# A change to a kernel

A Trainium2 kernel in raw Bass. Each change is traced through the code before it is run; then its result is given, and at the end why.

## The inputs

From the reference program:

~~~python
D_MODEL = 1024
BATCH = 1
SEQ = 1024
DEPTH = 1
CHUNK = 64
POOL_WIDTH = 1024
POOL_WINDOWS = (2, 4, 8, 16)
POOL_GROUPS = len(POOL_WINDOWS)
POOL_GROUP_WIDTH = POOL_WIDTH // POOL_GROUPS
HGRN_WIDTH = 1024
HGRN_EXPAND = 128
HGRN_HEADS = HGRN_WIDTH // HGRN_EXPAND
HGRN_HEAD_V = HGRN_WIDTH // HGRN_HEADS
MIX_WIDTH = POOL_WIDTH + HGRN_WIDTH
IN_WIDTH = 2 * POOL_WIDTH + 4 * HGRN_WIDTH
EPS = 1e-6
MIX_WIDTH_2 = D_MODEL
HEAD_DIM = 64
ATTN_WIDTH = MIX_WIDTH_2 // 2
ATTN_HEADS = ATTN_WIDTH // HEAD_DIM
SGU_WIDTH = MIX_WIDTH_2 - ATTN_WIDTH
SGU_GROUP_DIM = 64
SGU_GROUPS = SGU_WIDTH // SGU_GROUP_DIM
SGU_CHUNK = 128
DILATED_PATTERNS = ((128, 1), (512, 4), (2048, 16))
BLOCK_Q = 128
ROPE_THETA = 500000.0
ROT_DIM = HEAD_DIM // 4
ROT_HALF = ROT_DIM // 2
D_FF = ((8 * D_MODEL // 3 + 255) // 256) * 256
IN_PROJ_WIDTH = 3 * ATTN_WIDTH + 2 * SGU_WIDTH
RMS_EPS = 1e-6
LN_EPS = 1e-5
_drawn_inputs = setup_inputs
def setup_inputs(seed=0):
    out = dict(first_inputs(seed))
    for name, value in second_inputs(seed + 1).items():
        if name != "x":
            out[name + "_2"] = value
    return out
def setup_inputs(seed=0):
    import zlib
    import numpy as np
    out = dict(_drawn_inputs(seed))
    spreads = {}
    factors = {'ada_b': 3.178,
     'pool_scale': 12.975,
     'hgrn_norm_w': 10.055,
     'sgu_ln_gain_2': 6.401,
     'sgu_ln_bias_2': 35.819}
    for name, (base, spread) in spreads.items():
        noise = np.random.default_rng([zlib.crc32(name.encode()), seed]).standard_normal(out[name].shape)
        drawn = base * np.exp(spread * noise) if base else spread * noise
        out[name] = __import__('jax').numpy.asarray(drawn.astype(out[name].dtype))
    for name, factor in factors.items():
        out[name] = (out[name] * factor).astype(out[name].dtype)
    return out
~~~

## The kernel

This version passes the check below. Parts that the changes do not touch are left out, as marked.

~~~python
import math
from contextlib import ExitStack
import numpy as np
import concourse.bass as bass
import concourse.mybir as mybir
F32 = mybir.dt.float32
F32R = mybir.dt.float32r
I32 = mybir.dt.int32
ACT = mybir.ActivationFunctionType
ALU = mybir.AluOpType
AX = mybir.AxisListType
P = 128
D = 1024
S = 1024
KT = D // P
NT = S // P
HALF = 512
PAGE = 1024
HEADS = 8
SPANS = [64, 32, 16, 8, 4, 2, 1]
NL = len(SPANS)
# ... lines 22 to 24 left out
DH = 64
AH = 8
ATT = 512
ROT = 8
SGU_G = 8
D_FF = 2816
FT = D_FF // P
EPS = 1e-6
LN_EPS = 1e-5
# ... lines 34 to 37 left out
ROPE_STEPS = 17
NEG = -1e30
# ... lines 40 to 46 left out
U_HGRN = 0
U_POOL = U_HGRN + 4 * HEADS
U_OUT = U_POOL + 4 * GROUPS
U_IN2 = U_OUT + 16
U_OUT2 = U_IN2 + 20
U_GU = U_OUT2 + 8
# ... lines 53 to 60 stand in the diff
        def sb(name, shape, dt=F32):
            return ctx.enter_context(nc.sbuf_tensor(name, shape, dt))
        def sem(name):
            return ctx.enter_context(nc.semaphore(name))
        h_hi = sb("h_hi", [P, KT, S], F32R)
        h_lo = sb("h_lo", [P, KT, S], F32R)
        w_raw = sb("w_raw", [P, RAW, 1024])
        w_hi = sb("w_hi", [P, 2, 1024], F32R)
        w_lo = sb("w_lo", [P, 2, 1024], F32R)
        arena = sb("arena", [P, 27 * PAGE])
        ident = sb("ident", [P, P])
        ones = sb("ones", [P, P])
# ... lines 73 to 75 left out
        psum = ctx.enter_context(nc.psum_tensor("psum", [P, 8, HALF], F32))
        def page(i, n=1):
            return arena[:, i * PAGE:(i + n) * PAGE]
        def tiles(i, n=NT):
            return page(i, n).rearrange("p (t c) -> p t c", c=PAGE)
        def two_banks(slot):
            return psum[:, 2 * slot:2 * slot + 2, :].rearrange("p b n -> p (b n)")
        def col(name, i=0, n=1):
            return cols[:, VROW[name] + i:VROW[name] + i + n]
# ... lines 85 to 90 left out
        ss = st[:, 56:72]
        ms = st[:, 72:80]
        rstd = st[:, 80:88]
        end_decay = st[:, 88:96]
        mean = st[:, 96:104]
        neg_max = st[:, 104:112]
        r_den = st[:, 112:120]
        pos = st[:, 120:128]
        sums = st[:, 128:136]
        den_ = page(24)[:, 0:AH * NT]
        X0 = 0
        ADA = 8
        ACC = 17
        JUNK0 = 20
        ADAB = 21
        GATE_ROW = 26
# ... lines 107 to 113 stand in the diff
        RC = 20
        IDM = ident
# ... lines 116 to 119 left out
        vs_b, u_b, v_b, q_b, k_b = [page(4 * i, 4).rearrange("p (t c) -> p t c", c=ATT) for i in range(5)]
        SPAT, SPAT_T = 20, 21
        ROPE = page(22)
        ROPE_T = [page(23)[:, 0:512], page(23)[:, 512:1024], page(26)[:, 0:512]]
        JUNK3 = page(26)[:, 512:1024]
# ... lines 125 to 131 stand in the diff
        actp = [page(i) for i in range(FT)]
        y_half0 = page(22, 4).rearrange("p (t c) -> p t c", c=HALF)
        y_half1 = page(8, 4).rearrange("p (t c) -> p t c", c=HALF)
        x_mid = [nc.dram_tensor(f"x_mid{i}", [NT, P, D], F32, kind="Internal").ap() for i in range(2)]
        raw_in = [sem(f"raw_in{i}") for i in range(RAW)]
        w_rounded, w_ready, w_used = sem("w_rounded"), sem("w_ready"), sem("w_used")
# ... lines 138 to 146 left out
        sig_done, gsig_done, g_done, vt_done, q_done = (sem("sig_done"), sem("gsig_done"), sem("g_done"),
                                                        sem("vt_done"), sem("q_done"))
        f_done, k_done, fc_done, lf_done, b_done = (sem("f_done"), sem("k_done"), sem("fc_done"),
                                                    sem("lf_done"), sem("b_done"))
        eb_done, end_done, dk_done, ek_done, kdec_done, qe_done = (
            sem("eb_done"), sem("end_done"), sem("dk_done"), sem("ek_done"), sem("kdec_done"), sem("qe_done"))
        d_done, e_done, kl_done, lvl_done, task_full = (sem("d_done"), sem("e_done"), sem("kl_done"),
                                                        sem("lvl_done"), sem("task_full"))
        v_done, kd_done, diag_done, pick_done, s_done = (sem("v_done"), sem("kd_done"), sem("diag_done"),
                                                         sem("pick_done"), sem("s_done"))
        sq_done, ln_done, rs_done, o1_done, o_done = (sem("sq_done"), sem("ln_done"), sem("rs_done"),
                                                      sem("o1_done"), sem("o_done"))
# ... lines 159 to 164 left out
        in2_free, in2_full, lnrow_in, spat_in, bias_in, freq_in = (
            sem("in2_free"), sem("in2_full"), sem("lnrow_in"), sem("spat_in"), sem("bias_in"), sem("freq_in"))
        gelu_done, mean_done, var_done, lnorm = sem("gelu_done"), sem("mean_done"), sem("var_done"), sem("lnorm")
        tril_done, spat_full, spat_tr, sgu_full, sgu_done = (sem("tril_done"), sem("spat_full"), sem("spat_tr"),
                                                             sem("sgu_full"), sem("sgu_done"))
        rope_step, trig_done, rope_done = sem("rope_step"), sem("trig_done"), sem("rope_done")
        s_full, s_moved, max_done, p_done, pt_full, pt_done, pv_full, den_done, ao_done = (
            sem("s_full"), sem("s_moved"), sem("max_done"), sem("p_done"), sem("pt_full"), sem("pt_done"),
            sem("pv_full"), sem("den_done"), sem("ao_done"))
        gate_silu, act_done, out_sent, mixn_done = sem("gate_silu"), sem("act_done"), sem("out_sent"), sem("mixn_done")
        ln2_done = sem("ln2_done")
# ... lines 176 to 255 left out
        def _(pool):
# ... lines 257 to 273 left out
            for s in range(UNITS % 4):
# ... lines 275 to 292 stand in the diff
                wh = w_hi[:, c, kk * HALF:(kk + 1) * HALF]
                wl = w_lo[:, c, kk * HALF:(kk + 1) * HALF]
                pe.matmul(psum[:, t, :], xh, wh, start=start, stop=False)
# ... lines 296 to 327 left out
            V, KD, ATTN, SST = page(B_V), page(B_KD), page(B_ATT), page(B_S)
            def z_unit(u, j, out):
                pe.wait_ge(w_ready, u + 1)
# ... lines 331 to 413 stand in the diff
                pe.wait_ge(pw_in, 32)
                pw = page(PW[g // 2])[:, (g % 2) * HALF:(g % 2 + 1) * HALF].rearrange("p (c d) -> p c d", c=2)
                for dt in range(2):
                    if g:
                        pe.wait_ge(pmix_done, 2 * g + dt - 1)
                    else:
                        pe.wait_ge(o1_done if dt == 0 else ln_done, HEADS)
                    for half in range(2):
                        for c in range(2):
                            mm = pe.matmul(psum[:, 4 + 2 * dt + half, :], pw[:, c, dt * P:(dt + 1) * P],
# ... lines 424 to 438 stand in the diff
                pool_mix(g - 1)
            pool_mix(GROUPS - 1)
            def ring_unit(u, j, s0, start, last, e, n):
                pe.wait_ge(w_ready, u + 1)
                c, slot = u_par(u, j), j_par(j)
# ... lines 444 to 478 left out
            def tm_block(u, first, on_last, free):
                for j in range(4):
                    pe.wait_ge(w_ready, u + (j + 1))
                    for kk in range(2):
                        k = 2 * j + kk
                        for t in range(NT):
                            if k == 0 and free is not None:
                                free(t)
                            mm = tm_rows(j % 2, kk, k, t, k == 0, k == KT - 1)
# ... lines 488 to 491 left out
            with pe.Fori(1, 5) as b:
                tm_block(4 * b + U_IN2, False, in2_full, lambda t: pe.wait_ge(in2_free, 8 * b + (t - 7)))
            pe.wait_ge(in2_free, 40)
            pe.wait_ge(tril_done, 1)
# ... lines 496 to 513 stand in the diff
                    pe.wait_ge(s_moved, n - 1)
                po = DH * (h % 2)
                for c0 in range(0, (i + 1) * P, HALF):
                    c1 = min(c0 + HALF, (i + 1) * P)
                    o = two_banks(n % 2)[:, c0:c1]
                    qh, ql = [x[po:po + DH, h // 2, i * P:(i + 1) * P] for x in (h_hi, h_lo)]
                    kh, kl = [x[po:po + DH, 4 + h // 2, c0:c1] for x in (h_hi, h_lo)]
# ... lines 521 to 524 left out
            def p_t(n):
# ... lines 526 to 528 left out
                for j in range(n // AH + 1):
                    mm = pe.transpose(blocks128(two_banks(2), j), blocks128(probs[n % 4], j), ident[:])
                mm.then_inc(pt_full, 1)
# ... lines 532 to 542 stand in the diff
                if n < N:
                    qk(n)
                if 0 <= n - 2 < N:
# ... lines 546 to 551 stand in the diff
            pe.wait_ge(lo_done, 32)
# ... lines 553 to 573 left out
        def _(act):
# ... lines 575 to 588 left out
            def root(m):
                act.wait_ge(ms_done, m + 1)
                A(ms, ms, ACT.Sqrt).then_inc(sqrt_done, 1)
# ... lines 592 to 600 left out
            for t in range(NT):
# ... lines 602 to 604 left out
                A(page(JUNK0), tiles(X0)[:, t, :], ACT.Square, accum_out=ss[:, t:t + 1]).then_inc(ss_done, 1)
            root(0)
            act.wait_ge(mod_done, 2)
            take_hi(0, lambda k: mul_a[:, k:k + 1], lambda k: mod[:, k:k + 1])
# ... lines 609 to 615 stand in the diff
                    act.wait_ge(fc_done, it)
                A(page(B_SIG), two_banks(0), ACT.Sigmoid).then_inc(sig_done, 1)
                act.wait_ge(w_used, z0 + 2)
# ... lines 619 to 630 left out
            def take_v(it, z0):
                act.wait_ge(w_used, z0 + 3)
                copy(vt, two_banks(0)).then_inc(vt_done, 1)
            def back_a(h):
                act.wait_ge(b_done, h + 1)
# ... lines 636 to 644 stand in the diff
            def back_b(h):
# ... lines 646 to 655 stand in the diff
                return arena[:, bass.ds((MIX + 8 + it) * PAGE, PAGE)]
            front(0, 0)
            A(mix_slot(0), two_banks(1), ACT.Sigmoid).then_inc(gsig_done, 1)
# ... lines 659 to 728 left out
            act.dma_start(LN_ROWS[:, 0:512], ap["sgu_ln_gain_2"][0].partition_broadcast(P)).then_inc(lnrow_in, 16)
            act.dma_start(LN_ROWS[:, 512:1024], ap["sgu_ln_bias_2"][0].partition_broadcast(P)).then_inc(lnrow_in, 16)
# ... lines 731 to 767 stand in the diff
                    w = (n // AH + 1) * P
                    act.wait_ge(max_done, n + 1)
                    A(probs[n % 4][:, 0:w], probs[n % 4][:, 0:w], ACT.Exp, bias=neg_max[:, n % 8:n % 8 + 1],
# ... lines 771 to 778 stand in the diff
            root(4)
            root(5)
# ... lines 781 to 804 left out
        def _(dve):
            TT, TS, STT = dve.tensor_tensor, dve.tensor_scalar, dve.scalar_tensor_tensor
            def stats(m, src, width, eps):
                TS(ms, src, 1.0 / width, eps, ALU.mult, ALU.add).then_inc(ms_done, 1)
                dve.wait_ge(sqrt_done, m + 1)
                dve.reciprocal(rstd, ms).then_inc(rstd_done, 1)
                dve.wait_ge(rstd_done, m + 1)
# ... lines 812 to 862 left out
            TT(gate_row, two_banks(0), page(NPOST), ALU.mult).then_inc(mod_done, 1)
            take_lo(0, lambda k: mul_a[:, k:k + 1], lambda k: mod[:, k:k + 1])
            sig, kk_, bb, qq, qe = page(B_SIG), page(B_K), page(B_B), page(B_Q), page(B_QE)
            b_chunks = bb.rearrange("p (c t) -> p c t", t=P)
            def gate_g(it):
# ... lines 868 to 877 stand in the diff
                dve.wait_ge(lf_done, it + 1)
                for c in range(NT):
                    x = dve.tensor_tensor_scan(b_chunks[:, c, :], ones[:], b_chunks[:, c, :], 0.0, ALU.mult, ALU.add)
                x.then_inc(b_done, 1)
                dve.wait_ge(b_done, it + 1)
                kdt = page(B_KDT)
                TT(kdt.rearrange("p (c t) -> p c t", t=P), b_chunks[:, :, P - 1:P].to_broadcast([P, NT, P]), b_chunks, ALU.subtract).then_inc(dk_done, 1)
                dve.wait_ge(ek_done, it + 1)
                TT(kdt, kdt, kk_, ALU.mult).then_inc(kdec_done, 1)
            def halves(x, w):
# ... lines 888 to 984 stand in the diff
                m = mixp[2 * g + j]
                TT(m, m, two_banks(1), ALU.mult).then_inc(pg_done, 1)
# ... lines 987 to 1008 left out
            def pool_out(g):
                for dt in range(2):
                    dve.wait_ge(pm_full, 2 * g + dt + 1)
                    dve.wait_ge(pg_done, 2 * g + dt + 1)
# ... lines 1013 to 1022 stand in the diff
                pool_gate(g, 0)
                pool_gate(g, 1)
# ... lines 1025 to 1094 left out
            def wrapped(x):
# ... lines 1096 to 1098 left out
                rstep(TT(x, x, wrap, ALU.add))
                rstep(TS(x, x, PI_IN, -PI_IN, ALU.min, ALU.max))
            wrapped(ang)
# ... lines 1102 to 1120 stand in the diff
                        dve.wait_ge(in2_full, 7 * b + t + 1)
                    else:
                        dve.wait_ge(w_used, U_IN2 + 4 * b + 4)
                    if scale is None:
# ... lines 1125 to 1138 stand in the diff
                rstep(TT(tmp[0], tmp[0], tmp[1], ALU.subtract))
                rstep(TT(tmp[1], x2, cos4, ALU.mult))
                rstep(TT(tmp[2], x1, sin4, ALU.mult))
# ... lines 1142 to 1160 stand in the diff
                dve.wait_ge(s_full, n + 1)
                if n >= 4:
                    dve.wait_ge(pt_full, n - 3)
# ... lines 1164 to 1172 stand in the diff
                for t in range(NT):
                    TS(x[:, t, :], x[:, t, :], rstd[:, t:t + 1], None, ALU.mult).then_inc(mixn_done, 1)
# ... lines 1175 to 1203 left out
    bias = np.where(n > 0, np.log(np.maximum(n, 1)), NEG).astype(np.float32)
# ... lines 1205 to 1232 left out
~~~

## The check

Each version is built for the chip and then run in the instruction-level simulator with its race detector on. The run must end, and the outputs must be finite and agree with the reference within bounds. A version can fail by a data race, a semaphore race, a deadlock, NaN or inf, wrong values, a read of memory that it has not written, or a refusal by the build. The simulator fills memory that was never written with NaN and refuses most reads of bytes that still belong to an earlier tile. The race detector takes semaphore waits and drains, with what follows from them, as order. Queue order serves between TensorE's matmuls and transposes, except in the row-tile case below; on another engine it does not order a compute instruction's write after an earlier compute instruction's read, whatever the distance. It also counts as data races, when nothing orders them, two engines on one PSUM bank and 32-partition quadrant, reads included; two matmuls from different row tiles of one tiling mode into one bank and quadrant; and two Pool instructions in which different Q7 cores both read or both write the same 16 partitions, the cores being counted from each operand's start partition. A wait on an engine's compute instruction covers its earlier compute instructions. Most reads of SBUF or PSUM bytes last written under another tensor's name are refused, padding included.

## Change 1, to the kernel above

~~~diff
--- before.py
+++ after.py
@@ -53,8 +53,12 @@
 U_DOWN = U_GU + 2 * FT
 UNITS = U_DOWN + FT
 RAW = 4
+TASKS = 13
+SPAN_TASK = [4, 5, 6, 8, 9, 10, 11]
+SPAN_SLOT = [3, 2, 3, 3, 2, 3, 2]
+TASK_U, TASK_O, TASK_MS = 7, 12, 13
 C_U, C_G, C_Q, C_F, C_V, C_GH = 0, 8, 16, 24, 32, 40
-IN2_BLOCKS = [4, 3, 2, 0, 1]
+IN2_BLOCKS = [0, 1, 2, 3, 4]
 def program(nc, ap):
     ctx = ExitStack()
     with ctx:
@@ -107,7 +111,8 @@
         NPOST = 25
         MIX = 0
         B_SIG, B_K, B_B, B_Q, B_QE, B_VT, B_V, B_KDT, B_KD, B_ATT = range(16, 26)
-        B_S, B_D, B_KL, B_QL = 2, 3, 5, 7
+        B_SQ = 7
+        B_S, B_D, B_KL = 2, (3, 4, 7), 5
         U_PAGES = [(16, 21), (17, 18)]
         S_A, S_B = 22, 24
         PW = [23, 19]
@@ -125,7 +130,7 @@
         LN_ROWS = page(24)
         BIAS = page(25)
         probs = [page(16 + i) for i in range(4)]
-        probs_t = [page(0 + i) for i in range(2)]
+        probs_t = [page(22 + i) for i in range(2)]
         att_o = q_b
         POST_ROW = page(24)
         ROW_F = page(26)
@@ -275,18 +280,20 @@
                 split(UNITS // 4, s, False)
         @block.tensor
         def _(pe):
+            def fm_half(c, out, half):
+                o = out[:, half * HALF:(half + 1) * HALF]
+                for k in range(KT):
+                    wh = w_hi[:, c, k * P:(k + 1) * P]
+                    wl = w_lo[:, c, k * P:(k + 1) * P]
+                    xh = h_hi[:, k, half * HALF:(half + 1) * HALF]
+                    xl = h_lo[:, k, half * HALF:(half + 1) * HALF]
+                    pe.matmul(o, wh, xh, start=(k == 0), stop=False)
+                    pe.matmul(o, wh, xl, start=False, stop=False)
+                    mm = pe.matmul(o, wl, xh, start=False, stop=(k == KT - 1))
+                return mm
             def fm_unit(c, out):
-                for half in range(2):
-                    o = out[:, half * HALF:(half + 1) * HALF]
-                    for k in range(KT):
-                        wh = w_hi[:, c, k * P:(k + 1) * P]
-                        wl = w_lo[:, c, k * P:(k + 1) * P]
-                        xh = h_hi[:, k, half * HALF:(half + 1) * HALF]
-                        xl = h_lo[:, k, half * HALF:(half + 1) * HALF]
-                        pe.matmul(o, wh, xh, start=(k == 0), stop=False)
-                        pe.matmul(o, wh, xl, start=False, stop=False)
-                        mm = pe.matmul(o, wl, xh, start=False, stop=(k == KT - 1))
-                return mm
+                fm_half(c, out, 0)
+                return fm_half(c, out, 1)
             def tm_rows(c, kk, k, t, start, stop):
                 xh = h_hi[:, k, t * P:(t + 1) * P]
                 xl = h_lo[:, k, t * P:(t + 1) * P]
@@ -331,83 +338,97 @@
                 fm_unit(j % 2, out).then_inc(w_used, 1)
             def blocks128(x, i):
                 return x[:, i * P:(i + 1) * P]
-            def hgrn_a(h):
+            def task_t0(h):
                 pe.wait_ge(vt_done, h + 1)
-                pe.wait_ge(qe_done, h + 1)
+                pe.wait_ge(eb_done, h + 1)
                 for i in range(NT):
                     mm = pe.transpose(blocks128(two_banks(2), i), blocks128(page(B_VT), i), ident[:])
                 mm.then_inc(task_full, 1)
-            def hgrn_b(h):
+            def task_t1(h):
                 pe.wait_ge(kdec_done, h + 1)
-                pe.wait_ge(eb_done, h + 1)
+                pe.wait_ge(qe_done, h + 1)
                 for i in range(NT):
                     mm = pe.transpose(blocks128(two_banks(3), i), blocks128(page(B_KDT), i), ident[:])
                 mm.then_inc(task_full, 1)
+            def task_diag(h):
                 pe.wait_ge(v_done, h + 1)
                 pe.wait_ge(q_done, h + 1)
                 pe.wait_ge(k_done, h + 1)
                 for i in range(NT):
                     mm = pe.matmul(blocks128(two_banks(2), i), blocks128(page(B_K), i), blocks128(page(B_Q), i), start=True, stop=True)
                 mm.then_inc(task_full, 1)
+            def task_span(h, j):
+                taken = [(kd_done, h + 1), (diag_done, h + 1), (pick_done, NL * h + 1), (pick_done, NL * h + 3),
+                         (s_done, (NT - 1) * h + NT - 1), (pick_done, NL * h + 4), (pick_done, NL * h + 5)][j]
+                pe.wait_ge(*taken)
+                pe.wait_ge(lvl_done, NL * h + j + 1)
+                for i in range(NT):
+                    mm = pe.matmul(blocks128(two_banks(SPAN_SLOT[j]), i), blocks128(page(B_KL + j % 2), i),
+                                   blocks128(page(B_D[j % 3]), i), start=True, stop=True)
+                mm.then_inc(task_full, 1)
+            def task_u(h):
+                pe.wait_ge(pick_done, NL * h + 2)
                 pe.wait_ge(kd_done, h + 1)
-                levels(h, 0, 3)
-            def levels(h, j0, slot):
-                for j in (j0, j0 + 1):
-                    if j >= NL:
-                        continue
-                    pe.wait_ge(lvl_done, NL * h + j + 1)
-                    kl, ql = page(B_KL + j % 2), page(B_QL)[:, (j % 2) * HALF:(j % 2 + 1) * HALF]
-                    for i in range(NT):
-                        mm = pe.matmul(psum[:, 2 * slot + j - j0, i * 64:(i + 1) * 64], blocks128(kl, i),
-                                       ql[:, i * 64:(i + 1) * 64], start=True, stop=True)
+                for i in range(NT - 1):
+                    mm = pe.matmul(blocks128(two_banks(2), i), blocks128(KD, i), blocks128(V, i), start=True, stop=True)
                 mm.then_inc(task_full, 1)
-            def hgrn_c(h):
-                pe.wait_ge(diag_done, h + 1)
-                levels(h, 2, 2)
-                pe.wait_ge(pick_done, NL * h + 2)
-                levels(h, 4, 3)
-                pe.wait_ge(pick_done, NL * h + 4)
-                levels(h, 6, 2)
-                pe.wait_ge(pick_done, NL * h + 6)
-                for i in range(NT - 1):
-                    mm = pe.matmul(blocks128(two_banks(3), i), blocks128(KD, i), blocks128(V, i), start=True, stop=True)
-                mm.then_inc(task_full, 1)
-            def hgrn_d(h):
+            def task_o(h):
                 pe.wait_ge(pick_done, NL * h + NL)
                 pe.wait_ge(s_done, (NT - 1) * h + NT - 1)
                 pe.wait_ge(qe_done, h + 1)
                 for i in range(NT):
-                    mm = pe.matmul(blocks128(two_banks(2), i), blocks128(V, i), blocks128(ATTN, i), start=True, stop=(i == 0))
+                    mm = pe.matmul(blocks128(two_banks(3), i), blocks128(V, i), blocks128(ATTN, i), start=True, stop=(i == 0))
                     if i:
-                        mm = pe.matmul(blocks128(two_banks(2), i), blocks128(SST, i - 1), blocks128(page(B_QE), i), start=False, stop=True)
+                        mm = pe.matmul(blocks128(two_banks(3), i), blocks128(SST, i - 1), blocks128(page(B_QE), i), start=False, stop=True)
                 mm.then_inc(task_full, 1)
+            def task_ms(h):
                 pe.wait_ge(sq_done, h + 1)
                 for half in range(2):
-                    mm = pe.matmul(psum[:, 6 + half, :], ones[:], page(B_QL)[:, half * HALF:(half + 1) * HALF], start=True, stop=True)
+                    mm = pe.matmul(psum[:, 4 + half, :], ones[:], page(B_SQ)[:, half * HALF:(half + 1) * HALF], start=True, stop=True)
                 mm.then_inc(task_full, 1)
+            def head(h, z):
+                z(0, 0)
+                task_t0(h)
+                task_t1(h)
+                z(0, 1)
+                task_diag(h)
+                task_span(h, 0)
+                z(1, 0)
+                task_span(h, 1)
+                z(1, 1)
+                task_span(h, 2)
+                task_u(h)
+                z(2, 0)
+                task_span(h, 3)
+                z(2, 1)
+                task_span(h, 4)
+                z(3, 0)
+                task_span(h, 5)
+                z(3, 1)
+                task_span(h, 6)
+                task_o(h)
+                task_ms(h)
             for j in range(4):
                 if j >= 2:
                     pe.wait_ge(sig_done, 1)
                     pe.wait_ge(g_done, 1)
                 z_unit(j, j, two_banks(j % 2))
             with pe.Fori(1, HEADS) as it:
-                pe.wait_ge(vt_done, it)
-                z_unit(4 * it, 0, two_banks(0))
-                hgrn_a(it - 1)
-                pe.wait_ge(q_done, it)
-                z_unit(4 * it + 1, 1, two_banks(1))
-                hgrn_b(it - 1)
-                pe.wait_ge(sig_done, it + 1)
-                z_unit(4 * it + 2, 0, two_banks(0))
-                hgrn_c(it - 1)
-                pe.wait_ge(g_done, it + 1)
-                z_unit(4 * it + 3, 1, two_banks(1))
-                hgrn_d(it - 1)
-            def pool_unit(g, j):
+                def z_half(j, half):
+                    if half == 0:
+                        pe.wait_ge((vt_done, q_done, sig_done, g_done)[j], it + j // 2)
+                        pe.wait_ge(w_ready, 4 * it + (j + 1))
+                    mm = fm_half(j % 2, two_banks(j % 2), half)
+                    if half:
+                        mm.then_inc(w_used, 1)
+                head(it - 1, z_half)
+            def pool_slot(g, j):
                 if j % 2 == 0:
                     pe.wait_ge(pu_done, 2 * g + j // 2) if g or j else pe.wait_ge(vt_done, HEADS)
                 else:
                     pe.wait_ge(pg_done, 2 * g + j // 2) if g or j > 1 else pe.wait_ge(q_done, HEADS)
+            def pool_unit(g, j):
+                pool_slot(g, j)
                 z_unit(U_POOL + 4 * g + j, j, two_banks(j % 2))
             def pool_mix(g):
                 pe.wait_ge(pd_done, 2 * g + 2)
@@ -424,15 +445,14 @@
                                            page(U_PAGES[g % 2][c])[:, half * HALF:(half + 1) * HALF],
                                            start=(c == 0), stop=(c == 1))
                     mm.then_inc(pm_full, 1)
-            h = HEADS - 1
-            pool_unit(0, 0)
-            hgrn_a(h)
-            pool_unit(0, 1)
-            hgrn_b(h)
-            pool_unit(0, 2)
-            hgrn_c(h)
-            pool_unit(0, 3)
-            hgrn_d(h)
+            def pool_half(j, half):
+                if half == 0:
+                    pool_slot(0, j)
+                    pe.wait_ge(w_ready, U_POOL + j + 1)
+                mm = fm_half(j % 2, two_banks(j % 2), half)
+                if half:
+                    mm.then_inc(w_used, 1)
+            head(HEADS - 1, pool_half)
             for g in range(1, GROUPS):
                 for j in range(4):
                     pool_unit(g, j)
@@ -496,18 +516,11 @@
             for g in range(SGU_G):
                 mm = pe.transpose(blocks128(two_banks(0), g), blocks128(page(SPAT), g), ident[:])
             mm.then_inc(spat_full, 1)
-            pe.wait_ge(spat_tr, 1)
-            pe.wait_ge(ln2_done, 1)
-            for g in range(SGU_G):
-                if g >= 2:
-                    pe.wait_ge(sgu_done, g - 1)
-                pe.matmul(psum[:, 2 + g % 2, :], blocks128(page(SPAT_T), g), vs_b[:, :, g * DH:(g + 1) * DH],
-                          start=True, stop=True).then_inc(sgu_full, 1)
             pe.wait_ge(rope_done, 2)
             transposes(2, lambda t, k: (q_b, k_b)[k // 4][:, t, (k % 4) * P:(k % 4 + 1) * P])
             pe.wait_ge(hi_done, 24)
             pe.wait_ge(lo_done, 24)
-            pe.wait_ge(sgu_done, 8)
+            pe.wait_ge(spat_tr, 1)
             def qk(n):
                 i, h = n // AH, n % AH
                 if n >= 2:
@@ -532,11 +545,11 @@
             def pv(n):
                 i, h = n // AH, n % AH
                 pe.wait_ge(pt_done, n + 1)
-                if i >= 2:
-                    pe.wait_ge(ao_done, i - 1)
+                if n >= AH:
+                    pe.wait_ge(ao_done, (n - AH) // 4 + 1)
                 for j in range(i + 1):
-                    mm = pe.matmul(psum[:, 6 + i % 2, h * DH:(h + 1) * DH], blocks128(probs_t[n % 2], j),
-                                   v_b[:, j, h * DH:(h + 1) * DH], start=(j == 0), stop=(j == i))
+                    mm = pe.matmul(two_banks(3)[:, h * P:(h + 1) * P], blocks128(probs_t[n % 2], j),
+                                   v_b[:, j, (h // 2) * P:(h // 2 + 1) * P], start=(j == 0), stop=(j == i))
                 mm.then_inc(pv_full, 1)
             N = AH * NT
             for n in range(N + 3):
@@ -546,6 +559,13 @@
                     p_t(n - 2)
                 if 0 <= n - 3 < N:
                     pv(n - 3)
+            pe.wait_ge(ln2_done, 1)
+            pe.wait_ge(s_moved, N)
+            for g in range(SGU_G):
+                if g >= 2:
+                    pe.wait_ge(sgu_done, g - 1)
+                pe.matmul(psum[:, 2 + g % 2, :], blocks128(page(SPAT_T), g), vs_b[:, :, g * DH:(g + 1) * DH],
+                          start=True, stop=True).then_inc(sgu_full, 1)
             pe.wait_ge(mixn_done, 2 * NT)
             transposes(3, lambda t, k: (att_o, u_b)[k // 4][:, t, (k % 4) * P:(k % 4 + 1) * P])
             pe.wait_ge(hi_done, 32)
@@ -609,7 +629,7 @@
             bB, qe, vt = page(B_B), page(B_QE), page(B_VT)
             def span_exp(h, j):
                 act.wait_ge(d_done, NL * h + j + 1)
-                A(page(B_D + j % 2), page(B_D + j % 2), ACT.Exp).then_inc(e_done, 1)
+                A(page(B_D[j % 3]), page(B_D[j % 3]), ACT.Exp).then_inc(e_done, 1)
             def front(it, z0):
                 act.wait_ge(w_used, z0 + 1)
                 if not (type(it) is int and it == 0):
@@ -636,9 +656,9 @@
                 A(qe, bB, ACT.Exp).then_inc(eb_done, 1)
                 span_exp(h, 0)
                 span_exp(h, 1)
-                act.wait_ge(task_full, 10 * h + 1)
+                act.wait_ge(task_full, TASKS * h + 1)
                 copy(page(B_V), two_banks(2)).then_inc(v_done, 1)
-                act.wait_ge(task_full, 10 * h + 2)
+                act.wait_ge(task_full, TASKS * h + 2)
                 copy(page(B_KD), two_banks(3)).then_inc(kd_done, 1)
                 span_exp(h, 2)
                 span_exp(h, 3)
@@ -646,10 +666,10 @@
                 for j in range(4, NL):
                     span_exp(h, j)
             def back_c(h):
-                act.wait_ge(task_full, 10 * h + 9)
-                A(page(B_QL), two_banks(2), ACT.Square).then_inc(sq_done, 1)
-                act.wait_ge(task_full, 10 * h + 10)
-                A(page(B_KL), two_banks(3), ACT.Ln, scale=1.0 / P, bias=EPS).then_inc(ln_done, 1)
+                act.wait_ge(task_full, TASKS * h + TASK_O)
+                A(page(B_SQ), two_banks(3), ACT.Square).then_inc(sq_done, 1)
+                act.wait_ge(task_full, TASKS * h + TASK_MS)
+                A(page(B_KL), two_banks(2), ACT.Ln, scale=1.0 / P, bias=EPS).then_inc(ln_done, 1)
                 act.wait_ge(ln_done, h + 1)
                 A(page(B_KL), page(B_KL), ACT.Exp, scale=-0.5).then_inc(rs_done, 1)
             def mix_slot(it):
@@ -731,37 +751,36 @@
             act.dma_start(page(SPAT).rearrange("p (g j) -> p g j", g=SGU_G), ap["sgu_w_spatial_2"][0].rearrange("g i j -> i g j")).then_inc(spat_in, 16)
             act.dma_start(page(25)[:, 0:P], ap["k_tril"]).then_inc(spat_in, 16)
             act.dma_start(ROPE[:, 320:328], ap["k_inv_freq"]).then_inc(freq_in, 16)
+            act.wait_ge(rope_step, ROPE_STEPS)
+            A(ROPE[:, 0:64], ROPE[:, 0:64], ACT.Sin).then_inc(trig_done, 1)
+            A(ROPE[:, 64:128], ROPE[:, 64:128], ACT.Sin).then_inc(trig_done, 1)
+            act.wait_ge(tril_done, 1)
+            act.dma_start(BIAS, ap["k_bias"]).then_inc(bias_in, 16)
             act.wait_ge(spilled[0], 16 * NT)
-            for b, dst in enumerate((vs_b, u_b)):
+            for b, dst in ((3, u_b), (4, vs_b)):
                 for t in range(NT):
                     if t < NT - 1:
                         act.wait_ge(in2_full, 7 * b + t + 1)
                     else:
                         act.wait_ge(w_used, U_IN2 + 4 * b + 4)
-                    kw = {"accum_out": sums[:, t:t + 1]} if b == 0 else {}
+                    kw = {"accum_out": sums[:, t:t + 1]} if b == 4 else {}
                     A(dst[:, t, :], psum[:, t, :], ACT.Gelu, **kw).then_inc(in2_free, 1)
-            act.wait_ge(mean_done, 1)
-            for t in range(NT):
-                if t:
-                    act.wait_ge(var_done, t)
-                A(JUNK3, vs_b[:, t, :], ACT.Square, bias=mean[:, t:t + 1], accum_out=ss[:, t:t + 1]).then_inc(var_done, 1)
-            root(3)
-            act.wait_ge(rope_step, ROPE_STEPS)
-            A(ROPE[:, 0:64], ROPE[:, 0:64], ACT.Sin).then_inc(trig_done, 1)
-            A(ROPE[:, 64:128], ROPE[:, 64:128], ACT.Sin).then_inc(trig_done, 1)
             act.wait_ge(spat_full, 1)
             copy(page(SPAT_T), two_banks(0)).then_inc(spat_tr, 1)
-            act.wait_ge(tril_done, 1)
-            act.dma_start(BIAS, ap["k_bias"]).then_inc(bias_in, 16)
             take_hi(2)
+            def vs_variance():
+                act.wait_ge(mean_done, 1)
+                for t in range(NT):
+                    if t:
+                        act.wait_ge(var_done, t)
+                    A(JUNK3, vs_b[:, t, :], ACT.Square, bias=mean[:, t:t + 1], accum_out=ss[:, t:t + 1]).then_inc(var_done, 1)
+                root(3)
             N = AH * NT
             def pt_copy(n):
                 w = (n // AH + 1) * P
                 act.wait_ge(pt_full, n + 1)
                 if n >= 2:
                     act.wait_ge(pv_full, n - 1)
-                else:
-                    act.wait_ge(sgu_full, SGU_G)
                 copy(probs_t[n % 2][:, 0:w], two_banks(2)[:, 0:w]).then_inc(pt_done, 1)
             for n in range(N + 2):
                 if n < N:
@@ -771,8 +790,10 @@
                       accum_out=den_[:, n:n + 1]).then_inc(p_done, 1)
                 if n >= 2:
                     pt_copy(n - 2)
-            for a, (src, row) in enumerate(((att_o, ao_done), (u_b, sgu_done))):
-                act.wait_ge(row, 8)
+                if n == 9:
+                    vs_variance()
+            for a, (src, row, n) in enumerate(((att_o, ao_done, 2 * NT), (u_b, sgu_done, SGU_G))):
+                act.wait_ge(row, n)
                 for t in range(NT):
                     act.wait_ge(ss_done, 16 + 8 * a + t)
                     A(JUNK3, src[:, t, :], ACT.Square, accum_out=ss[:, t + 8 * a:t + 8 * a + 1]).then_inc(ss_done, 1)
@@ -868,10 +889,14 @@
                 dve.wait_ge(gsig_done, it + 1)
                 m = arena[:, bass.ds((MIX + 8 + it) * PAGE, PAGE)]
                 TT(m, m, two_banks(1), ALU.mult).then_inc(g_done, 1)
-            def gates(it, i):
+            def gate_f(it, last=None):
+                if last is not None:
+                    dve.wait_ge(task_full, last)
                 dve.wait_ge(sig_done, it + 1)
                 dve.wait_ge(lb_step, 5)
+                i = it
                 TS(sig, sig, one_lb[:, bass.ds(i, 1)], lb[:, bass.ds(i, 1)], ALU.mult, ALU.add).then_inc(f_done, 1)
+            def gates(it):
                 dve.wait_ge(f_done, it + 1)
                 TS(kk_, sig, -1.0, 1.0, ALU.mult, ALU.add).then_inc(k_done, 1)
                 TS(bb, sig, F_MIN, None, ALU.max).then_inc(fc_done, 1)
@@ -888,97 +913,96 @@
                 return x.rearrange("p (n u w) -> p n u w", u=2, w=w)
             def span_d(h, j):
                 w = SPANS[j]
-                d, b4 = halves(page(B_D + j % 2), w), halves(bb, w)
+                d, b4 = halves(page(B_D[j % 3]), w), halves(bb, w)
                 ref = b4[:, :, 0, w - 1:w].to_broadcast([P, S // (2 * w), w])
-                if j >= 2:
-                    dve.wait_ge(lvl_done, NL * h + j - 1)
+                if j >= 3:
+                    dve.wait_ge(task_full, TASKS * h + SPAN_TASK[j - 3])
                 else:
                     dve.wait_ge(qe_done, h + 1)
                 TT(d[:, :, 1, :], b4[:, :, 1, :], ref, ALU.subtract)
                 TT(d[:, :, 0, :], ref, b4[:, :, 0, :], ALU.subtract).then_inc(d_done, 1)
             def span_kq(h, j):
-                w = SPANS[j]
-                e = page(B_D + j % 2)
+                e = page(B_D[j % 3])
                 dve.wait_ge(e_done, NL * h + j + 1)
                 if j >= 2:
-                    dve.wait_ge(task_full, 10 * h + 4 + (j - 2) // 2)
+                    dve.wait_ge(task_full, TASKS * h + SPAN_TASK[j - 2])
                 TT(page(B_KL + j % 2), kk_, e, ALU.mult).then_inc(kl_done, 1)
-                ql = page(B_QL)[:, (j % 2) * HALF:(j % 2 + 1) * HALF].rearrange("p (n w) -> p n w", w=w)
-                TT(ql, halves(qq, w)[:, :, 1, :], halves(e, w)[:, :, 1, :], ALU.mult).then_inc(lvl_done, 1)
+                dve.wait_ge(kl_done, NL * h + j + 1)
+                TT(e, qq, e, ALU.mult).then_inc(lvl_done, 1)
             att3 = page(B_ATT).rearrange("p (i t) -> p i t", t=P)
             def pick(h, j, at):
                 w = SPANS[j]
-                slot = 3 if (j // 2) % 2 == 0 else 2
                 dve.wait_ge(const_in, 32)
                 dve.wait_ge(task_full, at[j][0])
                 dve.wait_ge(pick_done if j else diag_done, at[j][1])
-                to = page(B_ATT).rearrange("p (n u w) -> p n u w", u=2, w=w)[:, :, 1, :]
                 nb = P // (2 * w)
-                data = psum[:, 2 * slot + j % 2, :]
+                data = two_banks(SPAN_SLOT[j])
                 m = lvl_mask[:, j, :]
                 if w == 64:
-                    dve.copy_predicated(to, m.rearrange("p (a c) -> p a c", a=1).to_broadcast([P, NT, 64]),
-                                        data.rearrange("p (i c) -> p i c", c=64)).then_inc(pick_done, 1)
+                    to, data = [x.rearrange("p (n u w) -> p n u w", u=2, w=w)[:, :, 1, :] for x in (page(B_ATT), data)]
+                    m = m.rearrange("p (a c) -> p a c", a=1).to_broadcast([P, NT, 64])
                 else:
-                    to = page(B_ATT).rearrange("p (i n u w) -> p i n u w", i=NT, u=2, w=w)[:, :, :, 1, :]
-                    dve.copy_predicated(to, m.rearrange("p (a n w) -> p a n w", a=1, w=w).to_broadcast([P, NT, nb, w]),
-                                        data.rearrange("p (i n w) -> p i n w", i=NT, w=w)).then_inc(pick_done, 1)
-            def back_1(h):
+                    to, data = [x.rearrange("p (i n u w) -> p i n u w", i=NT, u=2, w=w)[:, :, :, 1, :] for x in (page(B_ATT), data)]
+                    m = m.rearrange("p (a n w) -> p a n w", a=1, w=w).to_broadcast([P, NT, nb, w])
+                dve.copy_predicated(to, m, data).then_inc(pick_done, 1)
+            def states(h):
+                dve.wait_ge(task_full, TASKS * h + TASK_U)
+                dve.wait_ge(end_done, h + 1)
+                sst = page(B_S)
+                for c in range(NT - 1):
+                    u = two_banks(2)[:, c * P:(c + 1) * P]
+                    if c == 0:
+                        dve.tensor_copy(sst[:, 0:P], u).then_inc(s_done, 1)
+                    else:
+                        dve.wait_ge(s_done, (NT - 1) * h + c)
+                        STT(sst[:, c * P:(c + 1) * P], sst[:, (c - 1) * P:c * P], end_decay[:, c:c + 1], u, ALU.mult, ALU.add).then_inc(s_done, 1)
+            def spans(h, gate, f):
+                at = [(TASKS * h + SPAN_TASK[min(j, 6) if j < 5 else 6], NL * h + j if j else h + 1) for j in range(NL)]
+                if type(h) is not int:
+                    at = [tuple(dve.snap(x) for x in a) for a in at]
                 dve.wait_ge(eb_done, h + 1)
                 dve.wait_ge(q_done, h + 1)
                 TT(qe, qe, qq, ALU.mult).then_inc(qe_done, 1)
                 span_d(h, 0)
                 span_d(h, 1)
                 span_kq(h, 0)
+                span_d(h, 2)
                 span_kq(h, 1)
-                span_d(h, 2)
+                dve.wait_ge(task_full, TASKS * h + 3)
+                TT(att3, two_banks(2).rearrange("p (i t) -> p i t", t=P), ident[:].rearrange("p (a t) -> p a t", a=1).to_broadcast([P, NT, P]), ALU.mult).then_inc(diag_done, 1)
+                span_kq(h, 2)
                 span_d(h, 3)
-                dve.wait_ge(task_full, 10 * h + 3)
-                TT(att3, two_banks(2).rearrange("p (i t) -> p i t", t=P), IDM[:].rearrange("p (a t) -> p a t", a=1).to_broadcast([P, NT, P]), ALU.mult).then_inc(diag_done, 1)
-            def back_2(h):
-                at = [(10 * h + (4 + j // 2 if j < NL - 1 else 8), NL * h + j if j else h + 1) for j in range(NL)]
-                if type(h) is not int:
-                    at = [tuple(dve.snap(x) for x in a) for a in at]
-                span_kq(h, 2)
+                pick(h, 0, at)
                 span_kq(h, 3)
                 span_d(h, 4)
+                pick(h, 1, at)
+                gate()
+                span_kq(h, 4)
                 span_d(h, 5)
-                pick(h, 0, at)
-                pick(h, 1, at)
-                span_kq(h, 4)
+                pick(h, 2, at)
+                states(h)
                 span_kq(h, 5)
                 span_d(h, 6)
-                pick(h, 2, at)
                 pick(h, 3, at)
                 span_kq(h, 6)
                 pick(h, 4, at)
+                f()
                 pick(h, 5, at)
-                dve.wait_ge(task_full, 10 * h + 8)
-                dve.wait_ge(end_done, h + 1)
-                sst = page(B_S)
-                for c in range(NT - 1):
-                    u = two_banks(3)[:, c * P:(c + 1) * P]
-                    if c == 0:
-                        dve.tensor_copy(sst[:, 0:P], u).then_inc(s_done, 1)
-                    else:
-                        dve.wait_ge(s_done, (NT - 1) * h + c)
-                        STT(sst[:, c * P:(c + 1) * P], sst[:, (c - 1) * P:c * P], end_decay[:, c:c + 1], u, ALU.mult, ALU.add).then_inc(s_done, 1)
                 pick(h, 6, at)
             def back_3(h):
                 dve.wait_ge(rs_done, h + 1)
                 t1 = page(B_ATT)
-                STT(t1, two_banks(2), col("hgrn_norm_w"), page(B_KL), ALU.mult, ALU.mult).then_inc(o1_done, 1)
+                STT(t1, two_banks(3), col("hgrn_norm_w"), page(B_KL), ALU.mult, ALU.mult).then_inc(o1_done, 1)
                 dve.wait_ge(o1_done, h + 1)
                 dve.wait_ge(g_done, h + 1)
                 m = arena[:, bass.ds((MIX + 8 + h) * PAGE, PAGE)]
                 TT(m, m, t1, ALU.mult).then_inc(o_done, 1)
             gate_g(0)
-            gates(0, 0)
+            gate_f(0)
+            gates(0)
             with dve.Fori(1, HEADS) as it:
-                back_1(it - 1)
-                gate_g(it)
-                back_2(it - 1)
-                gates(it, it)
+                spans(it - 1, lambda: gate_g(it), lambda: gate_f(it, TASKS * (it - 1) + SPAN_TASK[6]))
+                gates(it)
                 back_3(it - 1)
             def pool_gate(g, j):
                 dve.wait_ge(pgs_done, 2 * g + j + 1)
@@ -1013,10 +1037,7 @@
                     m = mixp[2 * g + dt]
                     STT(m, two_banks(2 + dt), col("pool_scale", 2 * g + dt), m, ALU.mult, ALU.mult).then_inc(pmix_done, 1)
             h = HEADS - 1
-            back_1(h)
-            pool_gate(0, 0)
-            back_2(h)
-            pool_gate(0, 1)
+            spans(h, lambda: pool_gate(0, 0), lambda: pool_gate(0, 1))
             back_3(h)
             window(0)
             for g in range(1, GROUPS):
@@ -1102,19 +1123,21 @@
             rstep(TS(ang2, ang, math.pi / 2, None, ALU.add))
             wrapped(ang2)
             assert steps_r[0] == ROPE_STEPS
-            dve.wait_ge(in2_free, NT)
-            TS(mean, sums, -1.0 / ATT, None, ALU.mult).then_inc(mean_done, 1)
-            dve.wait_ge(var_done, NT)
-            stats(3, ss[:, 0:8], ATT, LN_EPS)
-            dve.wait_ge(lnrow_in, 32)
-            for t in range(NT):
-                x = TS(vs_b[:, t, :], vs_b[:, t, :], mean[:, t:t + 1], rstd[:, t:t + 1], ALU.add, ALU.mult)
-            x.then_inc(lnorm, 1)
-            dve.wait_ge(lnorm, 1)
-            row3 = [LN_ROWS[:, a * ATT:(a + 1) * ATT].rearrange("p (a c) -> p a c", a=1).to_broadcast([P, NT, ATT]) for a in range(2)]
-            TT(vs_b, vs_b, row3[0], ALU.mult).then_inc(lnorm, 1)
-            dve.wait_ge(lnorm, 2)
-            TT(vs_b, vs_b, row3[1], ALU.add).then_inc(ln2_done, 1)
+            def vs_mean():
+                dve.wait_ge(in2_free, 40)
+                TS(mean, sums, -1.0 / ATT, None, ALU.mult).then_inc(mean_done, 1)
+            def vs_norm():
+                dve.wait_ge(var_done, NT)
+                stats(3, ss[:, 0:8], ATT, LN_EPS)
+                dve.wait_ge(lnrow_in, 32)
+                for t in range(NT):
+                    x = TS(vs_b[:, t, :], vs_b[:, t, :], mean[:, t:t + 1], rstd[:, t:t + 1], ALU.add, ALU.mult)
+                x.then_inc(lnorm, 1)
+                dve.wait_ge(lnorm, 1)
+                row3 = [LN_ROWS[:, a * ATT:(a + 1) * ATT].rearrange("p (a c) -> p a c", a=1).to_broadcast([P, NT, ATT]) for a in range(2)]
+                TT(vs_b, vs_b, row3[0], ALU.mult).then_inc(lnorm, 1)
+                dve.wait_ge(lnorm, 2)
+                TT(vs_b, vs_b, row3[1], ALU.add).then_inc(ln2_done, 1)
             def in2_copy(b, dst, scale):
                 for t in range(NT):
                     if t < NT - 1:
@@ -1125,14 +1148,11 @@
                         dve.tensor_copy(dst[:, t, :], psum[:, t, :]).then_inc(in2_free, 1)
                     else:
                         TS(dst[:, t, :], psum[:, t, :], scale, None, ALU.mult).then_inc(in2_free, 1)
-            in2_copy(2, v_b, None)
-            in2_copy(3, q_b, DH ** -0.5)
-            in2_copy(4, k_b, None)
-            dve.wait_ge(trig_done, 2)
-            dve.wait_ge(in2_free, 40)
             sin4, cos4 = [x.rearrange("p (t a f) -> p t a f", t=NT, a=1).to_broadcast([P, NT, AH, ROT]) for x in (ang, ang2)]
             tmp = [x.rearrange("p (t h f) -> p t h f", t=NT, h=AH) for x in ROPE_T]
-            for i, x in enumerate((q_b, k_b)):
+            def rotate(i, x):
+                dve.wait_ge(trig_done, 2)
+                dve.wait_ge(in2_free, NT * (i + 1))
                 x1, x2 = [x.rearrange("p t (h d) -> p t h d", d=DH)[:, :, :, a * ROT:(a + 1) * ROT] for a in range(2)]
                 rstep(TT(tmp[0], x1, cos4, ALU.mult))
                 rstep(TT(tmp[1], x2, sin4, ALU.mult))
@@ -1142,19 +1162,30 @@
                 rstep(dve.tensor_copy(x1, tmp[0]))
                 TT(x2, tmp[1], tmp[2], ALU.add).then_inc(rope_done, 1)
                 dve.wait_ge(rope_done, i + 1)
-            for g in range(SGU_G):
-                dve.wait_ge(sgu_full, g + 1)
-                ug = u_b[:, :, g * DH:(g + 1) * DH]
-                STT(ug, psum[:, 2 + g % 2, :].rearrange("p (t c) -> p t c", c=DH), col("sgu_b_spatial_2", g), ug,
-                    ALU.add, ALU.mult).then_inc(sgu_done, 1)
+            in2_copy(0, q_b, DH ** -0.5)
+            rotate(0, q_b)
+            in2_copy(1, k_b, None)
+            rotate(1, k_b)
+            in2_copy(2, v_b, None)
+            def spatial():
+                for g in range(SGU_G):
+                    dve.wait_ge(sgu_full, g + 1)
+                    ug = u_b[:, :, g * DH:(g + 1) * DH]
+                    STT(ug, psum[:, 2 + g % 2, :].rearrange("p (t c) -> p t c", c=DH), col("sgu_b_spatial_2", g), ug,
+                        ALU.add, ALU.mult).then_inc(sgu_done, 1)
             take_lo(2)
             dve.wait_ge(bias_in, 16)
-            def attended(i):
-                dve.wait_ge(pv_full, AH * (i + 1))
-                dve.reciprocal(r_den, den_[:, AH * i:AH * (i + 1)]).then_inc(den_done, 1)
-                dve.wait_ge(den_done, i + 1)
-                TT(att_o[:, i, :].rearrange("p (h d) -> p h d", d=DH), psum[:, 6 + i % 2, :].rearrange("p (h d) -> p h d", d=DH),
-                   r_den.rearrange("p (h a) -> p h a", a=1).to_broadcast([P, AH, DH]), ALU.mult).then_inc(ao_done, 1)
+            def attended(m):
+                i, hh = m // 2, m % 2
+                dve.wait_ge(pv_full, 4 * m + 4)
+                dve.reciprocal(r_den[:, 4 * hh:4 * hh + 4], den_[:, 4 * m:4 * m + 4]).then_inc(den_done, 1)
+                dve.wait_ge(den_done, m + 1)
+                for a in range(2):
+                    o = att_o[:, i, hh * 256:(hh + 1) * 256].rearrange("p (e a d) -> p e a d", a=2, d=DH)[:, :, a, :]
+                    src = psum[:, 6 + hh, :].rearrange("p (e a x d) -> p e a x d", a=2, x=2, d=DH)[:, :, a, a, :]
+                    r = r_den[:, 4 * hh:4 * hh + 4].rearrange("p (e a x) -> p e a x", a=2, x=1)[:, :, a, :].to_broadcast([P, 2, DH])
+                    x = TT(o, src, r, ALU.mult)
+                x.then_inc(ao_done, 1)
             for n in range(AH * NT):
                 i = n // AH
                 w = (i + 1) * P
@@ -1164,9 +1195,15 @@
                 TT(probs[n % 4][:, 0:w], two_banks(n % 2)[:, 0:w], BIAS[:, PAGE - w:PAGE], ALU.add).then_inc(s_moved, 1)
                 dve.wait_ge(s_moved, n + 1)
                 dve.reduce_max(neg_max[:, n % 8:n % 8 + 1], probs[n % 4][:, 0:w], AX.X, negate=True).then_inc(max_done, 1)
-                if n % AH == 4 and i:
-                    attended(i - 1)
-            attended(NT - 1)
+                if n >= 6 and n % 4 == 2:
+                    attended((n - 6) // 4)
+                if n == 8:
+                    vs_mean()
+                if n == 12:
+                    vs_norm()
+            attended(2 * NT - 2)
+            attended(2 * NT - 1)
+            spatial()
             for a, x in enumerate((att_o, u_b)):
                 dve.wait_ge(ss_done, 24 + 8 * a)
                 stats(4 + a, ss[:, 8 * a:8 * a + 8], ATT, EPS)
~~~

### Trace

**1. Hunks in order.**
- Constants: TASKS=13, SPAN_TASK, SPAN_SLOT; IN2_BLOCKS becomes 0..4.
- B_D becomes pages 3, 4, 7; B_SQ=7; B_QL is gone. `probs_t` moves to pages 22 and 23.
- PE: `fm_half`; the head is split into 13 tasks on PSUM slots 2 and 3, interleaved with half units on slots 0 and 1. Pool helpers are split alike.
- PE: the spatial matmuls move behind attention; `pv` writes 128 columns per head into banks 6 and 7.
- ACT: B_D indices, task counts, O in slot 3 and mean square in slot 2; Sin and the BIAS DMA come earlier; Gelu on blocks 3 and 4; `vs_variance` at n == 9.
- DVE: gates split, `span_d`/`span_kq`/`pick`/`states` merged into `spans`; `vs_mean` at n == 8, `vs_norm` at n == 12; `rotate` per block; `attended` per half row; `spatial` last.

**2. Task numbers.** PE order gives t0=1, t1=2, diag=3, span0=4, span1=5, span2=6, u=7, span3=8, span4=9, span5=10, span6=11, o=12, ms=13. SPAN_TASK [4,5,6,8,9,10,11] and 7, 12, 13 agree.

**3. Are slots 2 and 3 free at each write?** t0 waits `eb_done`, which ACT issues after the earlier Ln of slot 2, the loop order left out being assumed. t1 waits `qe_done`, behind the DVE o1 read of slot 3. diag waits `v_done`, span0 `kd_done`, span1 `diag_done`, span2 pick 1, u pick 2, span3 pick 3, span4 `s_done` 7h+7, span5 pick 4, span6 pick 5, o pick 7, ms `sq_done`. Each names the last reader of its slot.

**4. SBUF pages of the spans.** `span_d` for j=3 writes page 3 behind task 4, which read it; j=4 waits task 5, j=5 task 6, j=6 task 8. `TT(e, qq, e, ALU.mult)` overwrites e behind `kl_done`. Page 7 takes Square after task 12, and j=5 was its last span reader (task 10). The next head's j=2 write follows `rs_done`, which follows task 13. No free race is seen.

**5. Does a head cycle?** DVE pick 1 needs task 5; `gate` needs gsig, hence z(1,1), which PE issues right after span1. span3 needs pick 3, which needs e_done 5 from `back_b`. A `take_v` ahead of `back_b` on ACT would hang there, but that loop is in the left-out lines, so no verdict rests on it. `gate_f` waits task 11; span6 needs pick 5 and `lvl_done` 7h+7, both already issued before it.

**6. Pool handover.** `pool_mix(0)` takes banks 4,5 after `o1_done`, and o1 waited `rs_done`, behind Ln. Banks 6,7 follow in the same queue, so o1's read of slot 3 is covered too.

**7. In2 blocks.** Blocks are q, k, v on DVE, then u and vs on ACT. PE block 3 waits in2_free 17 up to 24 during k == 0, before any of its in2_full increments, so ACT's increments cannot stand in for DVE's. `vs_mean` waits 40, after both Gelu blocks.

**8. `pv` layout.** Head h writes columns h·128..; `v_b` supplies heads 2(h//2) and its neighbour. `attended` picks a=x=h%2 through `[:, :, a, a, :]`, two pairs per bank. For n=8, `pv` waits ao_done 1, the reader of bank 6; n=12 waits ao_done 2. The arithmetic holds.

**9. The moved norm and page 24.** Printed lines: `den_ = page(24)[:, 0:AH * NT]` and `LN_ROWS = page(24)`. The DMA is `act.dma_start(LN_ROWS[:, 0:512], ap["sgu_ln_gain_2"]...).then_inc(lnrow_in, 16)`. Formerly DVE waited `lnrow_in` 32 and finished the normalisation before attention, so `den_` was written only later. Now the wait sits in `vs_norm`, at n == 12. ACT's Exp at n=0 has `accum_out=den_[:, n:n + 1]`, a write to column 0 of page 24. What orders it behind the gain DMA? It waits `max_done` 1; the DVE work before that waits `bias_in`, `trig_done`, `in2_free` and `s_full`, none of them fed by that DMA. The Trainium skill's page on DMA bandwidth and descriptors says completion is not ordered by queue; only the full semaphore count shows that the data landed. ACT having issued the DMA therefore gives no order. Two writers of the same bytes stand from n=0 on with no wait on `lnrow_in` between them.

**10. Consequence even if the DMA landed long before.** Exp 0 to 9 put softmax sums into gain columns 0 to 9 before `TT(vs_b, vs_b, row3[0], ALU.mult)` reads them, so the gains would be wrong as well.

**11. ACT at n=9 against DVE at n=12.** ACT iteration 9 runs Exp 9, `pt_copy(7)`, then `vs_variance`. Its `root(3)` waits ms_done 4, which only `stats(3, ...)` in `vs_norm` supplies. DVE reaches that after the body of n=12, which starts with `dve.wait_ge(s_full, n + 1)`, 13. s_full 13 comes from qk(12), PE iteration 12. PE iteration 11 ends in pv(8), which waits pt_done 9; that is `pt_copy(8)`, ACT iteration 10, behind `root(3)`. The ring ACT → DVE → PE → ACT is closed: a certain hang, later than Exp 0.

**12. Other pages.** `probs_t` on 22 and 23 overlaps ROPE and ROPE_T. Their DVE readers precede `s_moved` on that queue, and `pt_copy` follows a chain from `s_moved`, so this is ordered. SPAT_T on page 21 stays untouched until the late spatial matmuls. These wait `s_moved` N before taking banks 2 and 3, and `sgu_done` guards the reuse.

**13. Weighing.** The hang holds on every schedule; the race on page 24 is likely. The `den_` write over the LN_ROWS DMA comes at attention step 0; the hang comes at steps 9 to 12. Wrong gains would be third and are never reached. A detector that takes only semaphore waits as order should report page 24 before the engines stop. Should it report only after the run, the hang would show instead. The forecast is a data race on page 24, with deadlock the close alternative.

Verdict before the run: it fails with a data race (chance of passing: 2 in 100).

### Result

The version deadlocked.

~~~text
DeadlockException: Deadlock detected!
simulate(): machine quiescent with 14 timeline(s) still parked — deadlock:
  Core 0: PE waits for ACT, ACT waits for DVE, DVE waits for PE.
  The program has branches, so an instruction said to be still to come may never run.
  Core 0: PE is stuck at I-3385 (Matmult, kernel.py:543): pt_done (Sem213) is 8 and must be >= 9. ACT I-6535 (Activation, kernel.py:597) would add 1, but comes 4 instructions after I-6530, where ACT is stuck; 55 more instructions would add to it.
  Core 0: ACT is stuck at I-6530 (Activation, kernel.py:611): ms_done (Sem132) is 3 and must be >= 4. DVE I-8075 (TensorScalarPtr, kernel.py:829) would add 1, but comes 3 instructions after I-8070, where DVE is stuck; 5 more instructions would add to it.
  Core 0: DVE is stuck at I-8070 (EventSemaphore, just before kernel.py:1195): s_full (Sem208) is 12 and mus
~~~

## Trying a fix

Step 11 found this ring: PE lacks `pt_done` 9, ACT lacks `ms_done` 4 inside `root(3)`, and DVE, whose line is cut, has `s_full` 12. A repair must start `vs_norm` before DVE needs 13. Step 9's `den_` overlap is cured too, since its sums would overwrite the gains.

~~~diff
--- before.py
+++ after.py
@@ -102,5 +102,5 @@
         pos = st[:, 120:128]
         sums = st[:, 128:136]
-        den_ = page(24)[:, 0:AH * NT]
+        den_ = page(26)[:, 0:AH * NT]
         X0 = 0
         ADA = 8
@@ -1200,5 +1200,5 @@
                 if n == 8:
                     vs_mean()
-                if n == 12:
+                if n == 10:
                     vs_norm()
             attended(2 * NT - 2)
~~~

At n == 10 DVE needs `s_full` 11 and, for `attended(1)`, `pv_full` 8; `pt_copy(7)` precedes `vs_variance`, so both arrive and `root(3)` gets its count. Page 26 below column 512 was last used by the rotations, which `max_done` orders before Exp, and `JUNK3` keeps the upper half. The risk is a left-out user of page 26, or a race later in the reworked code that the hang hid. Passing is somewhat more likely than not. Chance of passing: 69 in 100.

The patched version failed with a data race.

~~~text
RaceCondition: Single-core race (core 0)
READ(st) without proper synchronization with prior op WRITE(st) which is DVE instruction #940, but this READ is only synchronized with DVE instructions through #938.
Prior Instruction I-8413 : DVE Reciprocal wait:S[pv_full]>=60 out=[dt.float32@st_set+112:[[160, 128], [1, 4]]] in=[dt.float32@arena_set+26680:[[27648, 128], [1, 4]]]  update:S[den_done]++1
Current Instruction I-8415 : DVE TensorTensor wait:S[den_done]>=15 out=[dt.float32@arena_set+15872:[[27648, 128], [128, 2], [1, 64]]] in=[dt.float32@psum_set+3072:[[4096, 128], [256, 2], [1, 64]], dt.float32@st_set+112:[[160, 128], [2, 2], [0, 64]]] op=AluOpType.mult 
~~~

### A second try, on top of the first

The first try removed the hang; a fault it hid now shows. The READ of `st`, I-8415, waits for `den_done` 15, though I-8413, DVE #940, has just rewritten `r_den`. I-8413 waits for `pv_full` 60 and reads arena column 26680, page 26 plus 56, so it is `attended(14)`. The loop already calls that at n=62, since (62-6)//4 is 14. The added line `attended(2 * NT - 2)` calls it again: 15 increments have come before, so the wait passes without counting the new reciprocal's own, the sixteenth. `attended(15)` would then be short likewise, and `ao_done` would end at 17. Each half row needs one call. The loop covers 0 to 14, so only `attended(2 * NT - 1)` belongs after it.

~~~diff
--- before.py
+++ after.py
@@ -1202,5 +1202,4 @@
                 if n == 10:
                     vs_norm()
-            attended(2 * NT - 2)
             attended(2 * NT - 1)
             spatial()
~~~

With 16 calls, `den_done` and `ao_done` each end at 16, every reciprocal is counted by its own wait, and ACT's wait for `ao_done` 16 covers the last half row. The call at n=62 needs `pv_full` 60, from pv(59) in PE iteration 62, as in earlier rounds, so no ring opens. The late spatial part and the left-out tail, with its loads into pages 24 and 26, have not run yet; a pass is likelier than not. Chance of passing: 77 in 100.

The patched version passed the check.

The pass shows the three patches together clear the hang and the reported race; none was tested alone, and the `den_` move answers no message. The patched version was not run on a chip. The faults are cured, and nothing of the change is lost beyond `vs_norm` running two rounds earlier. The first try says "A repair must start `vs_norm` before DVE needs 13", which is too strict: by the printed waits, `vs_norm` could stay at n == 12 if ACT called `root(3)` at the end of its round 10, behind `pt_copy(8)`.

## Why change 1 failed

Each engine's stream stops at an unmet wait, so a ring of unmet waits that no other increment can meet is a certain hang. The rule comes from the code and the message. A chip would hang too (not run). The Trainium skill's page on debugging hangs lists unsatisfiable semaphore waits as a cause. Before the change the variance and the normalisation both finished ahead of attention, so their exchange crossed no pipelined round.

The runs showed a second fault. A wait for at least a count names a value, not an instruction. One call too many puts the count ahead, and that call's own wait and the later ones can be met before the work that they should cover. Formerly the loop called `attended(i - 1)` for rows 0 to 6, and `attended(NT - 1)` added row 7 once.

The trace in hindsight. Step 11 had the cycle, with its counts. Step 13 went wrong: it ranked the page 24 overlap first, resting on "should report page 24 before the engines stop". Nothing printed supports that reporting order. Step 11 was closed by counts alone, and the forecast should have weighed that certainty higher.

Step 3 also ends too broadly with "Each names the last reader of its slot". `task_ms` writes slot 2, but `sq_done` comes from a read of slot 3; the last reader of slot 2 is pick 7, which `task_o` waited for earlier on the same queue. For `task_o` the last reader of slot 3 is pick 6, which the wait for pick 7 covers. The conclusion that these slots are free stands.

The overlap is in the code: `den_` and `LN_ROWS` share page 24, and no printed wait ahead of Exp 0 names `lnrow_in`. No message names that pair, and the patched version puts `den_` on page 26, so how the detector treats it is not shown.

Step 8 checked the columns in `attended` but not its calls, and so missed the duplicate that the second run reported. The duplicate call also let `ao_done` reach 16 before the work of `attended(15)`, so ACT could read `att_o` too early. The patched version drops the extra call.

To carry over. When a two-engine exchange is moved into a software-pipelined loop, write down each engine's iteration at both ends and follow the pipeline's own waits between them. A cycle closed by exact counts should not be ranked below a race that is only supposed. List the arguments of every call that a loop makes, its last round included, before adding calls after it.
